# A change to a kernel

A Trainium2 kernel in raw Bass. Each change is traced through the code before it is run; then its result is given, and at the end why.

## The inputs

From the reference program:

~~~python
D_MODEL = 2048
BATCH = 1
SEQ = 512
DEPTH = 1
DEC_BATCH = 8
DEC_SEQ = 4
PAST_LEN = 1024
PAGE_SIZE = 128
N_HEADS = 8
N_KV_HEADS = 2
GQA = N_HEADS // N_KV_HEADS
HEAD_DIM = 128
ATTN_W = N_HEADS * HEAD_DIM
KV_W = N_KV_HEADS * HEAD_DIM
GATE_COLS = 3 * N_HEADS
BLOCK_CMP = 32
STRIDE_CMP = 16
CMP_HID = 256
SEL_BLOCK = 64
TOP_N = 16
WINDOW = 512
Q_BLOCK = 128
CONV_CH = D_MODEL - ATTN_W
CONV_W = 31
IN_COLS = ATTN_W + 6 * KV_W + GATE_COLS + 2 * CONV_CH
D_FF = 5632
FFN_CONV_W = 3
N_MEM = 256
MEM_HEADS = 4
MEM_HEAD_DIM = 128
MEM_W = MEM_HEADS * MEM_HEAD_DIM
ATTN_SCALE = HEAD_DIM ** -0.5
MEM_SCALE = MEM_HEAD_DIM ** -0.5
EPS = 1e-6
kernel_name = 'hymba_nsa_conformer_step'
~~~

## The kernel

This version passes the check below. Parts that the changes do not touch are left out, as marked.

~~~python
from contextlib import ExitStack
import numpy as np
import concourse.bass as bass
from concourse import mybir
F32 = mybir.dt.float32
I32 = mybir.dt.int32
ALU = mybir.AluOpType
ACT = mybir.ActivationFunctionType
AX_X = mybir.AxisListType.X
ds = bass.ds
P = 128
D = 2048
KT = D // P
SEQ = 512
NB, NT = 8, 4
SAMP = NB * NT
TOK = SEQ + SAMP
HALF = TOK // 2
# ... lines 19 to 24 left out
CT = CCH // P
# ... lines 26 to 28 left out
FT = FF // P
FW = 3
# ... lines 31 to 34 left out
BLK, STR, HID = 32, 16, 256
# ... lines 36 to 48 left out
N_QKV = 20
G_COL = ATT + 6 * KVW
GLU = G_COL + GATES
STEPS_GU = FT // 2
KEPT = 3
PARTS = [(FT - 2 * KEPT, 2 * KEPT), (0, 14), (14, 10), (24, 14)]
PRODUCTS = 7
# ... lines 56 to 82 left out
class Chain:
    def __init__(self, eng, sem, base=0):
        self.eng, self.sem, self.n = eng, sem, base
    def tick(self, ins):
        ins.then_inc(self.sem, 1)
        self.n = self.n + 1
    def wait(self):
        self.eng.wait_ge(self.sem, self.n)
    def step(self, ins):
        self.tick(ins)
        self.wait()
def hybrid_step(nc, A, O):
    _, CONST_AT, _ = constants()
    NCONST = max(b for _, b in CONST_AT.values())
    with ExitStack() as ctx:
# ... lines 98 to 101 left out
        XR = sb("xT_region_b", [P, 2 * KT * TOK + 32])
        XT = XR[:, 0:KT * TOK].rearrange("p (a b) -> p a b", a=KT)
        RB = XR[:, KT * TOK + 32:]
        SPILL = nc.dram_tensor("residual_spill", (P, KT * TOK), F32, kind="Internal").ap()
        GATED = nc.dram_tensor("gated_spill", (P, FT * TOK), F32, kind="Internal").ap()
        RC = sb("region_c", [P, N_QKV * TOK])
        RF = sb("region_f", [P, KT * TOK])
        RING = sb("weight_ring", [P, 4, 2048])
        VT = sb("v_tok", [P, 5, 4, DH])
        CST = sb("consts", [P, NCONST])
# ... lines 112 to 118 left out
        RSG = sb("rstd_and_scratch", [P, 2 * TOK])
        RS, SG = RSG[:, 0:TOK], RSG[:, TOK:2 * TOK]
        EX = sb("ext", [P, 2, SEQ + PREV + NB * (PREV + NT)])
# ... lines 122 to 124 left out
        CWT = sb("tile_taps", [P, 2, 35])
        PTB = sb("page_table", [1, NB * PAGES], I32)
        PS = ctx.enter_context(nc.psum_tensor("ps", [P, 8, 512], F32))
# ... lines 128 to 136 left out
        def flat(t, off, *shape, rows=P):
            n = int(np.prod(shape))
            v = t[0:rows, off:off + n]
            names = "abcd"[:len(shape)]
            if len(shape) == 1:
                return v
            return v.rearrange(f"p ({' '.join(names)}) -> p {' '.join(names)}", **dict(zip(names, shape)))
# ... lines 144 to 147 left out
        HTL = flat(RB, 0, KT, TOK)
        C = flat(RC, 0, N_QKV, TOK)
        MIX = flat(RF, 0, KT, TOK)
        PAIR = [PS[:, 2 * j:2 * j + 2, 0:HALF] for j in range(4)]
# ... lines 152 to 167 left out
        KX = [[(flat(XR, 0, STR - 1, 2, WIDE), 0, STR - 1), (flat(RF, 1536, 1, 2, WIDE), STR - 1, STR)],
              [(flat(XR, STR * 2 * WIDE, STR, 2, PAIRS), 0, STR)]]
        def kx_at(half, l):
            rows, l0, _ = KX[half][l >= STR - 1 and half == 0]
            return rows[:, l - l0]
        EXA = EX[:, :, :].rearrange("p a b -> p (a b)")
        SUMR = [EXA[:, HID * s:HID * (s + 1)] for s in range(3)]
# ... lines 175 to 246 left out
        OUT_PAIRS = KT // 2
        GU = OUT_PAIRS
        GU_END = GU + 2 * STEPS_GU
        down_plan, g = [], GU_END
        for f0, n in PARTS:
            down_plan.append((f0, n, g))
# ... lines 253 to 259 stand in the diff
                                       ("mem", 0), ("ffn", 0))):
            NRM[name] = (k, c, n)
            c += n
        ROOTS = {n: k - (k > 1) for n, (k, _, _) in NRM.items()}
        HBASE, c = {}, 0
# ... lines 265 to 270 left out
        for step in range(6):
            PAGE_AT[step] = jobs["pages"] + 2 * step
        for step in (6, 7):
# ... lines 274 to 344 left out
        def w2_job(p_, n):
            kind, half = divmod(p_, 2)
# ... lines 347 to 372 left out
        s_scr = sem("scores_read")
# ... lines 374 to 392 left out
        VTF = VT[:, :, :, :].rearrange("p a b c -> p (a b c)")
# ... lines 394 to 501 left out
        AT = flat(RC, 0, 2 * KEPT, TOK)
        ATS = [flat(RC, 2 * KEPT * TOK + KEPT * HALF * s, KEPT, HALF) for s in range(3)]
        GX = [flat(RC, 7616 + 562 * s, 2 + SEQ + NB * 6) for s in range(2)]
        FC = [flat(RC, 8740 + TOK * s, TOK) for s in range(2)]
        GSV = flat(RC, 9828, FT, 18)
        FP = flat(VTF, 1024, FT, 20)
        HTS = [flat(RF, 2176 * s, 8, HALF) for s in range(3)]
        WS = [flat(RF, 6528, 1024), flat(RF, 7552, 1024), flat(VTF, 0, 1024)]
# ... lines 510 to 512 left out
        EXF = EX[:, :, :].rearrange("p a b -> p (a b)")
# ... lines 514 to 520 left out
        FWT = [flat(RC, 9828 + FT * 18 + HALF // 2 + 20 * s, 20) for s in range(2)]
# ... lines 522 to 524 left out
        for c, (_, n) in enumerate(PARTS):
# ... lines 526 to 530 left out
        s_fc = sem("ffn_conv")
        s_fs = sem("ffn_silu")
        s_fl = sem("ffn_own")
        s_fw = [[sem(f"ffn_weights_loaded{k}{j}") for j in range(2)] for k in range(2)]
        s_prod = sem("ffn_products")
        s_wsum = sem("weight_sums")
        s_tsum = sem("token_sums")
        s_osum = sem("mix_token_sums")
        s_at = sem("ffn_products_gated")
        s_ar = sem("gated_rows_ready")
        s_ats = sem("gated_part_sums")
# ... lines 542 to 559 stand in the diff
        s_dq, DQ0 = s_pn, 96
# ... lines 561 to 566 stand in the diff
        s_quad = sem("quadrants_formed")
        YR = [flat(RC, 2048 * s, D) for s in range(5)]
        SQF = [RS[:, :], VTF[:, 1904:1904 + TOK]]
        XG = ring(0, 4, TOK)
        FRT, FRS = stat(5), stat(5)
        s_fsq = sem("final_squares_ready")
# ... lines 573 to 603 left out
        def s_job(k):
            if jobs["s_cmp"] <= k < end_of("s_cmp"):
                kv, gated = divmod(k - jobs["s_cmp"], 2)
# ... lines 607 to 640 left out
        def ffn_w(k, m, i=None):
            v = RING[:, 2 * k:2 * k + 2, :].rearrange("p j (m i c) -> p j m i c", i=2, c=P)[:, :, 0:m]
            return v if i is None else v[:, :, :, i, :]
        def wsum(ws, k, m):
            return ws[k].rearrange("p (m c) -> p m c", c=P)[:, 0:m, :]
        def prod(k, r):
# ... lines 647 to 659 stand in the diff
            return PS[:, b, QUARTER * n:QUARTER * (n + 1)]
        def steps(eng, n, body, peel=False):
            if peel:
                body(0)
            with eng.Fori(int(peel), n) as i:
# ... lines 665 to 667 left out
        def _(sp):
            sp.dma_start(CST[:, :], A["consts"]).then_inc(s_const, 16)
# ... lines 670 to 717 left out
            for step in range(32):
                p_, r = divmod(step, 8)
                b, pg4 = divmod(r, 2)
                kind, half = divmod(p_, 2)
# ... lines 722 to 846 left out
            def load_down(i, n, gd, rows):
                first = type(i) is int and gd == GU_END
# ... lines 849 to 857 left out
            for c, (f0, n, gd) in enumerate(down_plan):
# ... lines 859 to 863 left out
                if c + 1 < len(PARTS):
                    g0, m, _ = down_plan[c + 1]
# ... lines 866 to 878 left out
        def _(pe):
# ... lines 880 to 1140 left out
            lo, hi = HTL[:, 0:8, :], HTL[:, 8:16, :]
# ... lines 1142 to 1194 left out
            def second_layer(p_):
                kind, half = divmod(p_, 2)
# ... lines 1197 to 1223 left out
            for p_ in range(4):
                kind, half = divmod(p_, 2)
                later = NEXT if half else NEXTW
                for l in range(STR):
# ... lines 1228 to 1231 left out
                    first, last = l == 0, l == STR - 1
                    for f in range(HT):
                        c = slice(f * P, (f + 1) * P)
                        for r in ((0, 1, 2), (2, 1, 0))[f]:
                            if p_ and first:
                                pe.wait_ge(*((s_my, 2 * p_ - 1 + f), (s_yy, 4 * p_ - 3 + 2 * f), (s_yy, 4 * p_ - 2 + 2 * f))[r])
                            lhs = (SUMR[g % 3][:, c], w1[:, l, c], w1[:, STR + l, c])[r]
# ... lines 1239 to 1613 left out
            def first_pair(q):
                lo, hi = HTL[:, 0:8, :], HTL[:, 8:16, :]
# ... lines 1616 to 1636 left out
            def first_up(q):
                lo, hi = HTL[:, 0:8, :], HTL[:, 8:16, :]
                w = ffn_w(1, 8)
                for j in range(2):
                    pe.wait_ge(s_fw[1][j], 16 * (GU // 2 + 1))
# ... lines 1642 to 1646 left out
                product(1, 6, w[:, 1, :, 1, :], HTS[2])
                pe.wait_ge(s_wsum, 4 * q + 3)
                product(1, 3, w[:, 0, :, 1, :], lo[:, :, HALF:TOK])
                product(1, 2, wsum(WS, 1, 8), HTS[1])
                product(1, 4, wsum(WS, 0, 8), HTS[0])
                pe.wait_ge(s_wsum, 4 * q + 4)
# ... lines 1653 to 1669 stand in the diff
                    if m in (2, 3, 5):
                        pe.wait_ge(s_dsum, deep_sum_at(i, base, r, {2: 2, 3: 3, 5: 4}[m]))
                    for t in range(4):
# ... lines 1673 to 1689 stand in the diff
                body_product(0, 3, w[:, 0, :, 1, :], lo[:, :, HALF:TOK])
                pe.wait_ge(s_quad, now[1])
                body_product(0, 4, wsum(WS, 0, 8), HTS[0])
                pe.wait_ge(s_wsum, ws_at + 5)
                body_product(1, 3, v[:, 0, :, 1, :], lo[:, :, HALF:TOK])
                deep_product(i, base, 6, (now[1], now[2], now[2]))
                pe.wait_ge(s_wsum, ws_at + 8)
                deep_product(i, base, 5, (now[2], now[3], now[4]))
                pe.wait_ge(s_quad, now[6])
                body_product(1, 2, wsum(WS, 1, 8), HTS[1])
                pe.wait_ge(s_quad, now[7])
# ... lines 1701 to 1709 stand in the diff
                at = part_tiles[c].rearrange("p (m j) t -> p j m t", j=2)
                if c == 0:
                    a_ready = [(s_at, 6 * (KEPT - 1) + r) for r in (2, 1, 5, 4, 3, 6)]
                else:
                    a_ready = [(s_ald[c - 1], X_DONE + 16)] * 2 + [(s_ats, 2 * (f0 + n))] * 4
                if c + 1 < len(PARTS):
                    with pe.Fori(0, 4) as i:
# ... lines 1717 to 1719 left out
                for i in range(4):
# ... lines 1721 to 1727 left out
                    first, end, _ = late_turned(i)
# ... lines 1729 to 1751 left out
        def _(act):
# ... lines 1753 to 1878 left out
            for p_ in range(4):
                kind, half = divmod(p_, 2)
# ... lines 1881 to 2066 left out
            def half_root(h):
                act.wait_ge(s_nss, 3 - h)
                act.activation(SG[:, h * HALF:(h + 1) * HALF], PS[:, 7 - h, 0:HALF], ACT.Sqrt, bias=cst("eps"), scale=1.0 / D).then_inc(s_rt, 1)
# ... lines 2070 to 2077 left out
            def state_and_silu(i, base, formed, order):
                act.wait_ge(s_quad, at_body(i, base, formed))
                for t in range(2):
                    f = i * 2 + (2 * base + t)
                    act.activation(GSV[:, ds(f, 1), 0:2].rearrange("p o t -> p (o t)"), GX[t][:, SEQ:SEQ + 2], ACT.Copy)
                    act.activation(GSV[:, ds(f, 1), 2:18].rearrange("p o (b t) -> p (o b) t", b=NB),
                                   GX[t][:, 2 + SEQ:].rearrange("p (b t) -> p b t", b=NB)[:, :, 4:6], ACT.Copy)
# ... lines 2085 to 2101 stand in the diff
                with act.Fori(0, 4) as i:
                    for k in range(2):
                        first_product(i, gd + k, k)
            act.activation(FRT[:, 0:1], cst("eps"), ACT.Sqrt)
            ticks_at_last = FFN_TICKS - 32
            def final_square(t):
                act.wait_ge(s_fl, ticks_at_last + 4 * (t // 2 + 1))
# ... lines 2109 to 2112 left out
            for i in range(4):
                first_product(0, gd + 2 * i, 0)
                for t in range(4 * i - 4, 4 * i) if i else ():
                    final_square(t)
                    act.wait_ge(s_fsq, t + 1)
                    act.activation(XT[:, t, :], XT[:, t, :], ACT.Copy, scale=VEC[:, t, 4:5]).then_inc(s_fg, 1)
# ... lines 2119 to 2121 left out
                first, end, job = late_turned(i)
# ... lines 2123 to 2137 left out
        def _(dve):
# ... lines 2139 to 2157 left out
            def weight_sums(i, q, k, m, ws, middle=None):
                w = ffn_w(k, m)
                a11, a12, a21, a22 = w[:, 0, :, 0, :], w[:, 1, :, 0, :], w[:, 0, :, 1, :], w[:, 1, :, 1, :]
                s1, s2, s4 = [wsum(ws, r, m) for r in range(3)]
# ... lines 2162 to 2245 left out
            STEPS = 2 * (2 + 3 + 2 + (CW - 1) + 1 + 1)
            def conv_tiles(i):
                loop = Chain(dve, s_cvl, i * STEPS)
                for t in range(2):
                    ct = i * 2 + t
                    taps, E, S = CWT[:, t, :], ext_p[t], ext_s[t]
# ... lines 2252 to 2254 left out
                    first, second = PAIR[2 * t][:, 0, :], PAIR[2 * t][:, 1, :]
# ... lines 2256 to 2291 left out
            b11, b12, b21, b22 = [HTL[:, 8 * j:8 * j + 8, h * HALF:(h + 1) * HALF] for j in range(2) for h in range(2)]
# ... lines 2293 to 2298 left out
            def input_weight_sums(q, QWS=QWS):
                k, group = q % 2, SGR["qkv"] + q // 2 + 1 if q < QMEM else SGR["mq"]
                top, bottom = RING[:, 2 * k, :], RING[:, 2 * k + 1, :]
                a11, a12, a21, a22 = top[:, 0:1024], top[:, 1024:2048], bottom[:, 0:1024], bottom[:, 1024:2048]
# ... lines 2303 to 2328 left out
            def input_middle(q):
                U2, U3, _ = QU
# ... lines 2331 to 2421 left out
            def operands(p_, l):
                kind, half = divmod(p_, 2)
# ... lines 2424 to 2435 left out
                read = own.n
# ... lines 2437 to 2439 left out
            def outputs_summed(p_):
                kind, half = divmod(p_, 2)
# ... lines 2442 to 2649 left out
            b11, b12 = [MIX[:, CT:KT, h * HALF:(h + 1) * HALF] for h in range(2)]
# ... lines 2651 to 2669 left out
            b21, b22 = [C[:, 0:CT, h * HALF:(h + 1) * HALF] for h in range(2)]
# ... lines 2671 to 2695 left out
            def out_pairs(i):
                loop = Chain(dve, s_fl, i * 8)
# ... lines 2698 to 2728 left out
            b11, b12, b21, b22 = [HTL[:, 8 * j:8 * j + 8, h * HALF:(h + 1) * HALF] for j in range(2) for h in range(2)]
# ... lines 2730 to 2796 left out
            b11, b12, b21, b22 = [HTL[:, 8 * j:8 * j + 8, h * HALF:(h + 1) * HALF] for j in range(2) for h in range(2)]
# ... lines 2798 to 2849 left out
            dve.tensor_tensor(HTS[0], b22, HTS[1], ALU.subtract).then_inc(s_tsum, 1)
            dve.tensor_tensor(HTS[2], b21, HTS[1], ALU.subtract).then_inc(s_tsum, 1)
            dve.wait_ge(s_mst, 32)
            def gate_part(t, src, other):
                e, s_ = GX[t][:, 2:2 + SEQ], GX[t][:, 2 + SEQ:].rearrange("p (b t) -> p b t", b=NB)
                cut = SEQ - HALF
                dve.tensor_tensor(e[:, HALF:SEQ], src[:, 0:cut], other[:, 0:cut], ALU.add)
                return dve.tensor_tensor(s_[:, :, 2:6], src[:, cut:HALF].rearrange("p (b t) -> p b t", b=NB),
                                         other[:, cut:HALF].rearrange("p (b t) -> p b t", b=NB), ALU.add)
            def conv_tile(i, base, t, loop):
                f = i * 2 + (2 * base + t)
                E, S, W = GX[t][:, 0:2 + SEQ], GX[t][:, 2 + SEQ:].rearrange("p (b t) -> p b t", b=NB), FWT[t]
                Y, YS = FC[t][:, 0:SEQ], FC[t][:, SEQ:TOK].rearrange("p (b t) -> p b t", b=NB)
                loop.tick(dve.tensor_copy(W, FP[:, ds(f, 1), :].rearrange("p o c -> p (o c)")))
                loop.step(dve.tensor_copy(S[:, :, 0:2], FP[:, ds(f, 1), 0:16].rearrange("p o (b t) -> p (o b) t", b=NB)))
                loop.tick(dve.tensor_scalar(Y, E[:, 0:SEQ], W[:, 16:17], W[:, 19:20], ALU.mult, ALU.add))
                loop.step(dve.tensor_scalar(YS, S[:, :, 0:NT], W[:, 16:17], W[:, 19:20], ALU.mult, ALU.add))
                for w in range(1, FW):
                    loop.tick(dve.scalar_tensor_tensor(out=Y, in0=E[:, w:w + SEQ], scalar=W[:, 16 + w:17 + w], in1=Y, op0=ALU.mult, op1=ALU.add))
                    ins = dve.scalar_tensor_tensor(out=YS, in0=S[:, :, w:w + NT], scalar=W[:, 16 + w:17 + w], in1=YS, op0=ALU.mult, op1=ALU.add)
                    if w < FW - 1:
                        loop.step(ins)
# ... lines 2872 to 2880 stand in the diff
                if free is not None:
                    dve.wait_ge(s_prod, free)
                dve.tensor_tensor(s1, a21, a22, ALU.add).then_inc(s_dsum, 1)
                dve.wait_ge(s_dsum, deep_sum_at(i, base, r, 1))
                dve.tensor_tensor(s2, s1, a11, ALU.subtract).then_inc(s_dsum, 1)
                dve.tensor_tensor(s3, a11, a21, ALU.subtract).then_inc(s_dsum, 1)
                dve.wait_ge(s_dsum, deep_sum_at(i, base, r, 2))
                dve.tensor_tensor(s4, a12, s2, ALU.subtract).then_inc(s_dsum, 1)
            def first_gate_up():
                gu, q = GU, GU + 1
                loop = Chain(dve, s_fl, OUT_TICKS)
                done(0, gu, 1)
                dve.wait_ge(s_part, gu + 1)
                dve.tensor_tensor(GX[0][:, 2:2 + HALF], prod(0, 1), X1, ALU.add).then_inc(s_quad, 1)
                middle(0, gu, 0)
                gate_part(1, prod(0, 4), U3).then_inc(s_quad, 1)
                done(0, gu, 5)
                sums(0, gu, 4)
                gate_part(0, prod(0, 5), U4).then_inc(s_quad, 1)
                done(0, gu, 6)
                dve.tensor_tensor(GX[1][:, 2:2 + HALF], prod(0, 6), U3, ALU.add).then_inc(s_quad, 1)
# ... lines 2902 to 2906 left out
                lo, hi = slice(0, HALF), slice(HALF, TOK)
                def did(n):
                    dve.wait_ge(s_prod, PRODUCTS * q + n)
                did(2)
                dve.wait_ge(s_part, q + 1)
                dve.tensor_tensor(a0[:, lo], prod(1, 1), X1, ALU.add).then_inc(s_quad, 1)
# ... lines 2913 to 2917 left out
                dve.tensor_tensor(a1[:, lo], prod(1, 6), U3, ALU.add).then_inc(s_quad, 1)
# ... lines 2919 to 2923 left out
                deep_sums(0, 1, 1)
                did(7)
                sums(0, q, 5)
                dve.tensor_tensor(a0[:, hi], prod(1, 5), U4, ALU.add).then_inc(s_quad, 1)
                sums(0, q, 7)
                dve.wait_ge(s_fs, 1)
# ... lines 2930 to 2949 stand in the diff
                    two = blk.rearrange("p (a t) -> p a t", t=Q)
                    a, b, c = DEEP[r][2]
# ... lines 2952 to 2958 stand in the diff
                    own(n + 2)
                    dve.tensor_tensor(two[:, 0:5:4, :], deep_prod(r, 4).unsqueeze(1).broadcast_to([P, 2, Q]), two[:, 5:7, :], ALU.add).then_inc(s_dq, 1)
# ... lines 2961 to 2972 stand in the diff
                    dve.wait_ge(s_fw[0][j], i * 16 + 16 * (GU // 2 + base + 1))
                dve.wait_ge(s_prod, at_body(i, base - 1, 13))
                dve.tensor_tensor(s1g, w[:, 0, :, 1, :], w[:, 1, :, 1, :], ALU.add).then_inc(s_wsum, 1)
                summed(1)
                dve.tensor_tensor(s2, s1g, w[:, 0, :, 0, :], ALU.subtract).then_inc(s_wsum, 1)
                dve.tensor_tensor(w[:, 0, :, 1, :], w[:, 0, :, 0, :], w[:, 0, :, 1, :], ALU.subtract).then_inc(s_wsum, 1)
                deep_blocks(0)
                for j in range(2):
                    dve.wait_ge(s_fw[1][j], i * 16 + 16 * (GU // 2 + base + 1))
                dve.wait_ge(s_prod, at_body(i, base - 1, 14))
                dve.tensor_tensor(s1u, v[:, 0, :, 1, :], v[:, 1, :, 1, :], ALU.add).then_inc(s_wsum, 1)
                dve.tensor_tensor(v[:, 0, :, 1, :], v[:, 0, :, 0, :], v[:, 0, :, 1, :], ALU.subtract).then_inc(s_wsum, 1)
# ... lines 2985 to 2988 left out
                dve.tensor_tensor(w[:, 1, :, 0, :], w[:, 1, :, 0, :], s2, ALU.subtract).then_inc(s_wsum, 1)
                did(5)
                summed(6)
                dve.tensor_tensor(s2, s1u, v[:, 0, :, 0, :], ALU.subtract).then_inc(s_wsum, 1)
                summed(7)
                dve.tensor_tensor(v[:, 1, :, 0, :], v[:, 1, :, 0, :], s2, ALU.subtract).then_inc(s_wsum, 1)
                read(2)
                dve.tensor_tensor(GX[0][:, 2:2 + HALF], of_gate(0), of_gate(1), ALU.add)
                dve.tensor_tensor(U2, bank(0, 2), of_gate(0), ALU.add).then_inc(s_quad, 1)
# ... lines 2998 to 3003 left out
                gate_part(1, bank(0, 4), U3).then_inc(s_quad, 1)
# ... lines 3005 to 3007 left out
                lo, hi = slice(0, HALF), slice(HALF, TOK)
                if kept:
                    dve.wait_ge(s_ast, X_DONE + 16 * (STEPS_GU - KEPT))
                else:
                    dve.wait_ge(s_ast, i * 16 + X_DONE)
                dve.tensor_tensor(a0[:, lo], of_up(0), of_up(1), ALU.add)
# ... lines 3014 to 3020 stand in the diff
                deep_blocks(5)
                read(8)
                gate_part(0, of_gate(5), U4).then_inc(s_quad, 1)
                read(9)
                conv_tile(i, base, 0, loop)
                did(13)
                dve.tensor_tensor(U2, bank(1, 2), of_up(0), ALU.add).then_inc(s_quad, 1)
# ... lines 3028 to 3035 left out
                dve.tensor_tensor(a0[:, hi], of_up(5), U4, ALU.add).then_inc(s_quad, 1)
# ... lines 3037 to 3040 left out
                dve.wait_ge(s_fs, i * 2 + (2 * base + 1))
                dve.tensor_tensor(a1, a1, FC[1], ALU.mult).then_inc(done_, 1)
                dve.wait_ge(s_fs, i * 2 + (2 * base + 2))
                dve.tensor_tensor(a0, a0, FC[0], ALU.mult).then_inc(done_, 1)
                if not kept:
                    return
                t1, t2, t4 = [x[:, ds(i * 1, 1), :].rearrange("p o t -> p (o t)") for x in ATS]
                dve.wait_ge(s_at, i * 6 + 2)
                dve.tensor_tensor(t1, a0[:, hi], a0[:, lo], ALU.subtract).then_inc(s_at, 1)
                dve.tensor_tensor(a0[:, hi], a1[:, hi], a0[:, hi], ALU.subtract).then_inc(s_at, 1)
                dve.wait_ge(s_at, i * 6 + 3)
                dve.tensor_tensor(t2, a1[:, hi], t1, ALU.subtract).then_inc(s_at, 1)
# ... lines 3053 to 3060 stand in the diff
            dve.wait_ge(s_xs, XS0 + 32)
            for c, (f0, n, gd) in enumerate(down_plan[:-1]):
                def down(i):
                    loop = Chain(dve, s_fl, i * 8 + (DOWN_TICKS + 32 * c))
                    for k in range(2):
                        weight_sums(i, gd + k, k, n // 2, WS)
# ... lines 3067 to 3073 left out
            for i in range(4):
                loop = Chain(dve, s_fl, FFN_TICKS - 32 + 8 * i)
# ... lines 3076 to 3078 left out
                first, end, job = late_turned(i)
# ... lines 3080 to 3102 left out
        def _(pool):
# ... lines 3104 to 3149 left out
            pool.wait_ge(s_fw[0][0], 16)
            pool.dma_start(XR[:, 0:MID], SPILL[:, 0:MID]).then_inc(s_xb, 16)
            pool.wait_ge(s_so, 4)
            pool.wait_ge(s_fw[0][1], 16)
            pool.dma_start(XR[:, MID:KT * TOK], SPILL[:, MID:KT * TOK]).then_inc(s_xb, 16)
            for k, dst in enumerate((KMT, VMT)):
                pool.wait_ge(s_mke, k + 1)
                store(O[10 + k][0, 0].rearrange("(a p) h d -> p a (h d)", p=P), dst, s_mst)
            pool.wait_ge(s_mst, 32)
            for n, o in (("cache_k_win", 16), ("cache_v_win", 17)):
                store(O[o][0, :, 0:WIN - NT], A[n][0, :, NT:WIN])
            store(O[18][0, :, 0:PREV - NT, :], A["state_conv"][0, :, NT:PREV, :])
            pool.wait_ge(s_xs, XS0 + 16)
# ... lines 3163 to 3169 stand in the diff
                pool.tensor_tensor(t1, b12, b11, ALU.subtract).then_inc(s_hd, 1)
                pool.wait_ge(s_hd, HD0 + 3 * n + 1)
# ... lines 3172 to 3178 stand in the diff
            for c in range(1, len(PARTS)):
                at = part_tiles[c].rearrange("p (m j) t -> p j m t", j=2)
                pool.wait_ge(s_ald[c - 1], X_DONE + 16)
                for m in range(PARTS[c][1] // 2):
                    b11, b12, b21, b22 = [at[:, j, m, h * HALF:(h + 1) * HALF] for j in range(2) for h in range(2)]
# ... lines 3184 to 3190 stand in the diff
                    pool.tensor_tensor(b12, b22, b12, ALU.subtract).then_inc(s_ats, 1)
                    pool.wait_ge(s_ats, n + 2)
                    pool.tensor_tensor(t4, b21, t2, ALU.subtract).then_inc(s_ats, 1)
            turned(pool, end_of("ffs"))
            store(O[9][0, 0], FSR[0:2, :], s_fss)
# ... lines 3196 to 3215 left out
def kernel(**inputs):
# ... lines 3217 to 3219 left out
    consts, _, gate_rows = constants()
# ... lines 3221 to 3230 left out
~~~

## The check

Each version is built for the chip and then run in the instruction-level simulator with its race detector on. The run must end, and the outputs must be finite and agree with the reference within bounds. A version can fail by a data race, a semaphore race, a deadlock, NaN or inf, wrong values, a read of memory that it has not written, or a refusal by the build. The simulator fills memory that was never written with NaN and refuses most reads of bytes that still belong to an earlier tile.

## Change 1, to the kernel above

~~~diff
--- before.py
+++ after.py
@@ -253,7 +253,8 @@
             g += 8
         FFN_PAIRS = g
         OUT_TICKS = 4 * OUT_PAIRS
-        DOWN_TICKS = OUT_TICKS + 14 * STEPS_GU
+        FIVE = STEPS_GU - KEPT - 1
+        DOWN_TICKS = OUT_TICKS + 14 * (KEPT + 1) + 10 * FIVE
         FFN_TICKS = DOWN_TICKS + 32 * len(PARTS)
         NRM, c = {}, 0
         for k, (name, n) in enumerate((("mix", 0), ("lnmu", 8), ("lnvar", 8), ("gconv", 8), ("gattn", 0),
@@ -542,18 +543,23 @@
         s_ald, s_ast, s_fss = s_x[0:3], s_x[4], s_mst
         X_DONE, MST_DONE = 16, 32
         QUARTER = HALF // 2
-        DEEP = {0: (0, 0, (0, 1, 2)), 1: (1, 0, (3, 4, 5)), 6: (1, 1, (2, 3, 4)), 5: (1, 0, (5, 6, 7))}
-        DEEP_AT = {0: 0, 1: 2, 6: 8, 5: 10}
-        ORDER = (0, 1, 6, 5)
+        DEEP = {0: (0, 0, (0, 1, 2)), 1: (1, 0, (3, 4, 5)), 6: (1, 1, (2, 3, 4)), 5: (1, 0, (5, 6, 7)), 4: (0, 0, (2, 3, 4))}
+        DEEP_AT = {0: 0, 1: 2, 6: 8, 5: 10, 4: 12}
+        ORDER = (0, 1, 6, 5, 4)
+        FIVE_BANK = [{2: 6, 3: 7}, {3: 0, 2: 1}]
         B_BANK = [{2: 6, 3: 7, 4: 0}, {3: 1, 2: 0, 4: 3}]
-        HDEEP = {r: [flat(XR, 1632 * n + 544 * t, 4, QUARTER) for t in range(3)] for n, r in enumerate(ORDER)}
+        HDEEP = {r: [flat(XR, 1632 * n + 544 * t, 4, QUARTER) for t in range(3)] for n, r in enumerate(ORDER[:4])}
+        HDEEP[4] = [flat(RC, 2 * TOK + 544 * t, 4, QUARTER) for t in range(4)]
         SPARE = 2 * KEPT * TOK + 3 * KEPT * HALF
         WEVEN = [flat(XR, 6528 + 512 * t, 4, P) for t in range(4)]
         WODD = [flat(RC, SPARE + 952, 4, P), flat(W2[:, :, :, :].rearrange("p a b c -> p (a b c)"), 0, 4, P),
                 flat(VTF, 1904, 4, P), flat(EXF, 4 * HALF, 4, P)]
         THIRD = RING[:, 3, :].rearrange("p (m i c) -> p m i c", i=2, c=P)[:, 0:4, 0, :]
         WDEEP = {0: WEVEN, 6: WEVEN, 1: WODD, 5: WODD[:2] + [THIRD] + WODD[3:]}
-        DBLK = {0: CST[:, P:P + 7 * QUARTER], 1: RSG[:, 0:7 * QUARTER], 6: RSG[:, 0:7 * QUARTER], 5: flat(RC, SPARE, 7 * QUARTER)}
+        WFOUR = [flat(RC, 2 * TOK + 2176 + 512 * t, 4, P) for t in range(3)]
+        WDEEP[4] = WFOUR[:2] + [flat(VTF, 0, 8, P)[:, 0:4, :], WFOUR[2]]
+        U2J, U3J, U4J = EXF[:, 0:TOK], EXF[:, TOK:2 * TOK], flat(RC, 2 * TOK + 2176 + 1536, TOK)
+        DBLK = {4: RSG[:, 0:7 * QUARTER], 0: CST[:, P:P + 7 * QUARTER], 1: RSG[:, 0:7 * QUARTER], 6: RSG[:, 0:7 * QUARTER], 5: flat(RC, SPARE, 7 * QUARTER)}
         DX = flat(RC, 9828 + FT * 18, QUARTER)
         s_dsum, DSUM0 = s_ex, 96
         s_dx, DX0 = s_my, 8
@@ -561,6 +567,7 @@
         s_hd, HD0 = s_nm, 8
         s_xs, XS0 = s_w2, 32
         s_dg, DG0 = s_sc, 32
+        s_tap, TAP0 = s_scr, 32
         s_xr, XR0 = s_kmr[0], 64
         PART_SKIP = 2 * (STEPS_GU - 1)
         s_part = sem("partial_copied")
@@ -647,13 +654,24 @@
             return PS[:, (7 * k + r) % 8, 0:HALF]
         def at_body(i, base, n):
             return i * (2 * PRODUCTS) + (PRODUCTS * (GU + 2 * base) + n)
+        def joint_at(i, base, per, n):
+            if base <= 1 or base == FIVE:
+                return i * (5 * per) + (5 * per * (base - 1) + n)
+            return i * (4 * per) + (5 * per * FIVE + 4 * per * (base - FIVE - 1) + n)
         def deep_sum_at(i, base, r, n):
-            return i * 16 + (DSUM0 + 16 * (base - 1) + 4 * ORDER.index(r) + n)
+            return joint_at(i, base, 4, DSUM0 + 4 * ORDER.index(r) + n)
+        def deep_weights(r):
+            if r == 4:
+                a, b = wsum(WS, 0, 8), wsum(WS, 2, 8)
+            else:
+                j, half, _ = DEEP[r]
+                a, b = [ffn_w(k, 8)[:, j, :, half, :] for k in range(2)]
+            return a[:, 0:4, :], a[:, 4:8, :], b[:, 0:4, :], b[:, 4:8, :]
         def deep_slot(r, m):
             return DEEP[r][2][m // 3], m % 3
         def deep_operand(r):
-            if r == 6:
-                return HTS[2]
+            if r in (4, 6):
+                return HTS[0 if r == 4 else 2]
             return HTL[:, 8 * min(r, 1):8 * min(r, 1) + 8, HALF:TOK] if r == 5 else HTL[:, 8 * r:8 * r + 8, 0:HALF]
         def deep_prod(r, m):
             b, n = deep_slot(r, m)
@@ -1653,17 +1671,17 @@
                 product(1, 5, wsum(WS, 2, 8), hi[:, :, HALF:TOK])
             h_ready = [(s_h, HBASE["ffn"] + 8), (s_h, HBASE["ffn"] + 16), (s_tsum, 2), (s_tsum, 1), (s_tsum, 3), (s_tsum, 4)]
             def deep_product(i, base, r, before):
-                j, half, _ = DEEP[r]
-                w, v = ffn_w(0, 8), ffn_w(1, 8)
-                a11, a12, a22 = w[:, j, 0:4, half, :], w[:, j, 4:8, half, :], v[:, j, 4:8, half, :]
+                j = DEEP[r][0]
+                a11, a12, _, a22 = deep_weights(r)
                 b = deep_operand(r)
                 b11, t3, b21, b22 = [b[:, 4 * h:4 * h + 4, c * QUARTER:(c + 1) * QUARTER] for h in range(2) for c in range(2)]
                 s1, s2, s3, s4 = WDEEP[r]
-                t1, t2, t4 = HDEEP[r]
+                t1, t2, t4 = HDEEP[r][:3]
+                t3 = HDEEP[r][3] if r == 4 else t3
                 pairs = [(a11, b11), (a12, b21), (s2, t2), (s3, t3), (s1, t1), (s4, b22), (a22, t4)]
                 for k in range(2):
                     pe.wait_ge(s_fw[k][j], i * 16 + 16 * (GU // 2 + base + 1))
-                pe.wait_ge(s_hd, HD0 + 13 + ORDER.index(r))
+                pe.wait_ge(s_hd, HD0 + (16 if r == 4 else 17 + ORDER.index(r)))
                 for m, (lhs, rhs) in enumerate(pairs):
                     if m % 3 == 0:
                         pe.wait_ge(s_quad, before[m // 3])
@@ -1673,17 +1691,37 @@
                         mm = pe.matmul(deep_prod(r, m), lhs[:, t, :], rhs[:, t, :], start=(t == 0), stop=(t == 3))
                     if m >= 5:
                         mm.then_inc(s_prod, 1)
-            def body_product(k, r, lhs, rhs):
+            def body_product(k, r, lhs, rhs, banks=B_BANK):
                 for t in range(8):
-                    mm = pe.matmul(PS[:, B_BANK[k][r], 0:HALF], lhs[:, t, :], rhs[:, t, :], start=(t == 0), stop=(t == 7))
+                    mm = pe.matmul(PS[:, banks[k][r], 0:HALF], lhs[:, t, :], rhs[:, t, :], start=(t == 0), stop=(t == 7))
                 mm.then_inc(s_prod, 1)
-            def gate_up(i, base=0):
+            def five(i, first=False):
+                lo = HTL[:, 0:8, :]
+                last, now = [[at_body(i, b - 1, n) for n in range(15)] for b in range(2)]
+                ws_at = i * 8 + 4 * GU
+                w, v = ffn_w(0, 8), ffn_w(1, 8)
+                deep_product(i, 0, 0, (last[8], last[9], last[10]) if first else (last[6], last[6], last[9]))
+                deep_product(i, 0, 1, (last[13], last[14], last[14]) if first else (last[9], last[9], last[9]))
+                pe.wait_ge(s_wsum, ws_at + 2)
+                body_product(0, 2, wsum(WS, 1, 8), HTS[1], FIVE_BANK)
+                pe.wait_ge(s_wsum, ws_at + 3)
+                body_product(0, 3, w[:, 0, :, 1, :], lo[:, :, HALF:TOK], FIVE_BANK)
+                pe.wait_ge(s_wsum, ws_at + 5)
+                pe.wait_ge(s_quad, now[1])
+                body_product(1, 3, v[:, 0, :, 1, :], lo[:, :, HALF:TOK], FIVE_BANK)
+                pe.wait_ge(s_wsum, ws_at + 6)
+                body_product(1, 2, wsum(WS, 1, 8), HTS[1], FIVE_BANK)
+                deep_product(i, 0, 6, (now[1], now[2], now[2]))
+                pe.wait_ge(s_wsum, ws_at + 8)
+                deep_product(i, 0, 5, (now[2], now[3], now[4]))
+                deep_product(i, 0, 4, (now[7], now[7], now[7]))
+            def gate_up(i, base=0, after_five=False):
                 lo = HTL[:, 0:8, :]
                 last, now = [[at_body(i, base - 1 + b, n) for n in range(15)] for b in range(2)]
                 ws_at = i * 8 + (4 * (GU + 2 * base))
                 w, v = ffn_w(0, 8), ffn_w(1, 8)
-                deep_product(i, base, 0, (last[10], last[11], last[11]))
-                deep_product(i, base, 1, (last[13], last[14], last[14]))
+                deep_product(i, base, 0, (last[6], last[6], last[9]) if after_five else (last[10], last[11], last[11]))
+                deep_product(i, base, 1, (last[9], last[9], last[9]) if after_five else (last[13], last[14], last[14]))
                 pe.wait_ge(s_wsum, ws_at + 2)
                 body_product(0, 2, wsum(WS, 1, 8), HTS[1])
                 pe.wait_ge(s_wsum, ws_at + 3)
@@ -1701,9 +1739,11 @@
                 body_product(1, 4, wsum(WS, 2, 8), HTS[0])
             first_pair(GU)
             first_up(GU + 1)
-            with pe.Fori(1, STEPS_GU - KEPT) as i:
-                gate_up(i)
-            with pe.Fori(0, KEPT) as i:
+            five(1, first=True)
+            with pe.Fori(2, FIVE + 1) as i:
+                five(i)
+            gate_up(0, STEPS_GU - KEPT, after_five=True)
+            with pe.Fori(1, KEPT) as i:
                 gate_up(i, STEPS_GU - KEPT)
             pe.wait_ge(s_quad, PRODUCTS * GU_END)
             for c, (f0, n, gd) in enumerate(down_plan):
@@ -2085,17 +2125,49 @@
                 for n, t in enumerate(order):
                     act.wait_ge(s_fc, i * 2 + (2 * base + n + 1))
                     act.activation(FC[t], FC[t], ACT.Silu).then_inc(s_fs, 1)
+            def first_copied(i, base, r, read):
+                act.wait_ge(s_prod, at_body(i, base, DEEP_AT[r] + 1))
+                act.wait_ge(s_quad, read)
+                act.activation(DX, deep_prod(r, 0), ACT.Copy).then_inc(s_dx, 1)
+            def first_taps(i, base):
+                act.wait_ge(s_quad, at_body(i, base, 13))
+                for t in (1, 0):
+                    f = i * 2 + (2 * base + t)
+                    S = GX[t][:, 2 + SEQ:].rearrange("p (b t) -> p b t", b=NB)
+                    YS = FC[t][:, SEQ:TOK].rearrange("p (b t) -> p b t", b=NB)
+                    act.activation(FC[t][:, 0:SEQ], GX[t][:, 0:SEQ], ACT.Identity, bias=FWT[t][:, 19:20], scale=FWT[t][:, 16:17])
+                    act.activation(YS, S[:, :, 0:NT], ACT.Identity, bias=FWT[t][:, 19:20], scale=FWT[t][:, 16:17]).then_inc(s_tap, 1)
+                for t in (1, 0):
+                    f = i * 2 + (2 * base + t)
+                    act.activation(GSV[:, ds(f, 1), 0:2].rearrange("p o t -> p (o t)"), GX[t][:, SEQ:SEQ + 2], ACT.Copy)
+                    act.activation(GSV[:, ds(f, 1), 2:18].rearrange("p o (b t) -> p (o b) t", b=NB),
+                                   GX[t][:, 2 + SEQ:].rearrange("p (b t) -> p b t", b=NB)[:, :, 4:6], ACT.Copy)
+            def silus(i, base):
+                for n, t in enumerate((1, 0)):
+                    act.wait_ge(s_fc, i * 2 + (2 * base + n + 1))
+                    act.activation(FC[t], FC[t], ACT.Silu).then_inc(s_fs, 1)
+            def five(i, tail=True):
+                first_copied(i, 0, 0, at_body(i, -1, 9))
+                if tail:
+                    first_taps(i, -1)
+                first_copied(i, 0, 1, at_body(i, 0, 1))
+                if tail:
+                    silus(i, -1)
+                first_copied(i, 0, 6, at_body(i, 0, 2))
+                first_copied(i, 0, 5, at_body(i, 0, 7))
+                first_copied(i, 0, 4, at_body(i, 0, 8))
             def gate_up(i, base=0):
-                for r, read in ((0, at_body(i, base - 1, 8)), (1, at_body(i, base, 1)), (6, at_body(i, base, 2)), (5, at_body(i, base, 7))):
-                    act.wait_ge(s_prod, at_body(i, base, DEEP_AT[r] + 1))
-                    act.wait_ge(s_quad, read)
-                    act.activation(DX, deep_prod(r, 0), ACT.Copy).then_inc(s_dx, 1)
+                for r, read in ((0, at_body(i, base - 1, 9)), (1, at_body(i, base, 1)), (6, at_body(i, base, 2)), (5, at_body(i, base, 7))):
+                    first_copied(i, base, r, read)
                 state_and_silu(i, base, 9, (1, 0))
             first_product(0, GU, 0)
             first_product(0, GU + 1, 1)
             state_and_silu(0, 0, PRODUCTS, (0, 1))
-            with act.Fori(1, STEPS_GU - KEPT) as i:
-                gate_up(i)
+            five(1, tail=False)
+            with act.Fori(2, FIVE + 1) as i:
+                five(i)
+            first_taps(0, FIVE)
+            silus(0, FIVE)
             with act.Fori(0, KEPT) as i:
                 gate_up(i, STEPS_GU - KEPT)
             for _, _, gd in down_plan[:-1]:
@@ -2872,9 +2944,8 @@
                     else:
                         ins.then_inc(s_fc, 1)
             def deep_sums(i, base, r, free=None):
-                j, half, _ = DEEP[r]
-                w, v = ffn_w(0, 8), ffn_w(1, 8)
-                a11, a12, a21, a22 = w[:, j, 0:4, half, :], w[:, j, 4:8, half, :], v[:, j, 0:4, half, :], v[:, j, 4:8, half, :]
+                j = DEEP[r][0]
+                a11, a12, a21, a22 = deep_weights(r)
                 s1, s2, s3, s4 = WDEEP[r]
                 for k in range(2):
                     dve.wait_ge(s_fw[k][j], i * 16 + 16 * (GU // 2 + base + 1))
@@ -2930,20 +3001,20 @@
                 dve.tensor_tensor(a0, a0, FC[0], ALU.mult).then_inc(s_ar, 1)
                 dve.wait_ge(s_fs, 2)
                 dve.tensor_tensor(a1, a1, FC[1], ALU.mult).then_inc(s_ar, 1)
-            def gate_up(i, base=0, kept=False, last=False):
-                loop = Chain(dve, s_fl, i * 14 + (OUT_TICKS + 14 * base))
-                ws_at = i * 8 + (4 * (GU + 2 * base))
-                Q = QUARTER
-                c0 = DBLK[0]
-                gate0, up0 = c0[:, Q:3 * Q], c0[:, 3 * Q:5 * Q]
+            Q = QUARTER
+            def of_gate(r):
+                return DBLK[r][:, Q:3 * Q]
+            def of_up(r):
+                return DBLK[r][:, 3 * Q:5 * Q]
+            def waits_of(i, base):
                 def did(n):
                     dve.wait_ge(s_prod, at_body(i, base, n))
                 def read(n):
                     dve.wait_ge(s_quad, at_body(i, base, n))
                 def own(n):
-                    dve.wait_ge(s_dq, i * 12 + (DQ0 + 12 * (base - 1) + n))
+                    dve.wait_ge(s_dq, joint_at(i, base, 3, DQ0 + n))
                 def summed(n):
-                    dve.wait_ge(s_wsum, ws_at + n)
+                    dve.wait_ge(s_wsum, i * 8 + (4 * (GU + 2 * base) + n))
                 def deep_blocks(r):
                     n = 3 * ORDER.index(r)
                     blk = DBLK[r]
@@ -2952,7 +3023,7 @@
                     m56 = bass.AP(PS, 512 * b + 2 * Q, [[8 * 512, P], [512 * (c - b) - 2 * Q, 2], [1, Q]])
                     m12 = PS[:, a, Q:3 * Q].rearrange("p (a t) -> p a t", a=2)
                     did(DEEP_AT[r] + 1)
-                    dve.wait_ge(s_dx, i * 4 + (DX0 + 4 * (base - 1) + ORDER.index(r) + 1))
+                    dve.wait_ge(s_dx, joint_at(i, base, 1, DX0 + ORDER.index(r) + 1))
                     dve.tensor_tensor(two[:, 1:6:4, :], m12, DX.unsqueeze(1).broadcast_to([P, 2, Q]), ALU.add).then_inc(s_dq, 1)
                     own(n + 1)
                     dve.tensor_tensor(blk[:, 6 * Q:7 * Q], deep_prod(r, 3), blk[:, 5 * Q:6 * Q], ALU.add).then_inc(s_dq, 1)
@@ -2961,12 +3032,104 @@
                     own(n + 3)
                     did(DEEP_AT[r] + 2)
                     dve.tensor_tensor(two[:, 2:4, :], m56, two[:, 0:7:6, :], ALU.add).then_inc(s_quad, 1)
+                return did, read, summed, deep_blocks
+            LO, HI = slice(0, HALF), slice(HALF, TOK)
+            U2S, U3S, U4S = [[x[:, LO], x[:, HI]] for x in (U2J, U3J, U4J)]
+            def quadrants(i, base):
+                _, read, _, deep_blocks = waits_of(i, base)
+                read(9)
+                dve.tensor_tensor(U4J, DBLK[4][:, Q:5 * Q], U2J, ALU.add).then_inc(s_quad, 1)
+                gate_part(1, of_gate(4), U3S[0]).then_inc(s_quad, 1)
+                dve.tensor_tensor(AT[:, 1, HI], of_up(4), U3S[1], ALU.add).then_inc(s_quad, 1)
+                read(10)
+                gate_part(0, of_gate(5), U4S[0]).then_inc(s_quad, 1)
+                dve.tensor_tensor(AT[:, 0, HI], of_up(5), U4S[1], ALU.add).then_inc(s_quad, 1)
+            def later_taps(i, base):
+                for n, t in enumerate((1, 0)):
+                    loop = Chain(dve, s_fl, i * 10 + (OUT_TICKS + 14 + 10 * (base - 1) + 4 + 3 * n))
+                    E, S, W = GX[t][:, 0:2 + SEQ], GX[t][:, 2 + SEQ:].rearrange("p (b t) -> p b t", b=NB), FWT[t]
+                    Y, YS = FC[t][:, 0:SEQ], FC[t][:, SEQ:TOK].rearrange("p (b t) -> p b t", b=NB)
+                    dve.wait_ge(s_tap, i * 2 + (TAP0 + 2 * (base - 1) + n + 1))
+                    for w in range(1, FW):
+                        loop.tick(dve.scalar_tensor_tensor(out=Y, in0=E[:, w:w + SEQ], scalar=W[:, 16 + w:17 + w], in1=Y, op0=ALU.mult, op1=ALU.add))
+                        ins = dve.scalar_tensor_tensor(out=YS, in0=S[:, :, w:w + NT], scalar=W[:, 16 + w:17 + w], in1=YS, op0=ALU.mult, op1=ALU.add)
+                        if w < FW - 1:
+                            loop.step(ins)
+                        else:
+                            ins.then_inc(s_fc, 1)
+            def gated(i, base):
+                dve.wait_ge(s_quad, at_body(i, base, 14))
+                for n, t in enumerate((1, 0)):
+                    dve.wait_ge(s_fs, i * 2 + (2 * base + n + 1))
+                    dve.tensor_tensor(AT[:, t, :], AT[:, t, :], FC[t], ALU.mult).then_inc(s_ar, 1)
+            def five(i, tail=True):
+                did, read, summed, deep_blocks = waits_of(i, 0)
+                w, v = ffn_w(0, 8), ffn_w(1, 8)
+                s1g, s1u, s2 = wsum(WS, 0, 8), wsum(WS, 2, 8), wsum(WS, 1, 8)
+                if tail:
+                    waits_of(i, -1)[3](4)
+                    deep_sums(i, 0, 1, at_body(i, -1, 12))
+                    quadrants(i, -1)
+                for j in range(2):
+                    dve.wait_ge(s_fw[0][j], i * 16 + 16 * (GU // 2 + 1))
+                dve.wait_ge(s_prod, at_body(i, -1, 14))
+                dve.tensor_tensor(s1g, w[:, 0, :, 1, :], w[:, 1, :, 1, :], ALU.add).then_inc(s_wsum, 1)
+                summed(1)
+                dve.tensor_tensor(s2, s1g, w[:, 0, :, 0, :], ALU.subtract).then_inc(s_wsum, 1)
+                dve.tensor_tensor(w[:, 0, :, 1, :], w[:, 0, :, 0, :], w[:, 0, :, 1, :], ALU.subtract).then_inc(s_wsum, 1)
+                deep_blocks(0)
+                for j in range(2):
+                    dve.wait_ge(s_fw[1][j], i * 16 + 16 * (GU // 2 + 1))
+                dve.tensor_tensor(s1u, v[:, 0, :, 1, :], v[:, 1, :, 1, :], ALU.add).then_inc(s_wsum, 1)
+                dve.tensor_tensor(v[:, 0, :, 1, :], v[:, 0, :, 0, :], v[:, 0, :, 1, :], ALU.subtract).then_inc(s_wsum, 1)
+                if tail:
+                    later_taps(i, -1)
+                did(4)
+                summed(2)
+                dve.tensor_tensor(w[:, 1, :, 0, :], w[:, 1, :, 0, :], s2, ALU.subtract).then_inc(s_wsum, 1)
+                did(5)
+                summed(6)
+                dve.tensor_tensor(s2, s1u, v[:, 0, :, 0, :], ALU.subtract).then_inc(s_wsum, 1)
+                deep_blocks(1)
+                if tail:
+                    gated(i, -1)
+                dve.tensor_tensor(U2S[0], PS[:, FIVE_BANK[0][2], 0:HALF], of_gate(0), ALU.add).then_inc(s_quad, 1)
+                did(6)
+                read(3)
+                dve.tensor_tensor(U3S[0], PS[:, FIVE_BANK[0][3], 0:HALF], U2S[0], ALU.add).then_inc(s_quad, 1)
+                deep_sums(i, 0, 6, at_body(i, 0, 2))
+                summed(7)
+                dve.tensor_tensor(v[:, 1, :, 0, :], v[:, 1, :, 0, :], s2, ALU.subtract).then_inc(s_wsum, 1)
+                did(8)
+                dve.tensor_tensor(U2S[1], PS[:, FIVE_BANK[1][2], 0:HALF], of_up(0), ALU.add).then_inc(s_quad, 1)
+                read(5)
+                dve.tensor_tensor(U3S[1], PS[:, FIVE_BANK[1][3], 0:HALF], U2S[1], ALU.add).then_inc(s_quad, 1)
+                summed(8)
+                deep_sums(i, 0, 5, at_body(i, 0, 4))
+                read(2)
+                dve.wait_ge(s_ast, i * 16 + X_DONE)
+                dve.tensor_tensor(GX[0][:, 2:2 + HALF], of_gate(0), of_gate(1), ALU.add)
+                dve.tensor_tensor(AT[:, 0, LO], of_up(0), of_up(1), ALU.add)
+                loop = Chain(dve, s_fl, i * 10 + (OUT_TICKS + 14 - 10))
+                for t in (1, 0):
+                    f = i * 2 + t
+                    loop.tick(dve.tensor_copy(FWT[t], FP[:, ds(f, 1), :].rearrange("p o c -> p (o c)")))
+                    loop.tick(dve.tensor_copy(GX[t][:, 2 + SEQ:].rearrange("p (b t) -> p b t", b=NB)[:, :, 0:2],
+                                              FP[:, ds(f, 1), 0:16].rearrange("p o (b t) -> p (o b) t", b=NB)))
+                deep_blocks(6)
+                read(7)
+                dve.tensor_tensor(GX[1][:, 2:2 + HALF], of_gate(6), U3S[0], ALU.add)
+                dve.tensor_tensor(AT[:, 1, LO], of_up(6), U3S[1], ALU.add)
+                deep_sums(i, 0, 4)
+                deep_sums(i, 1, 0, at_body(i, 0, 10))
+                deep_blocks(5)
+            def gate_up(i, base=0, kept=False, last=False):
+                loop = Chain(dve, s_fl, i * 14 + (OUT_TICKS + 14 + 10 * FIVE + 14 * (base - FIVE - 1)))
+                c0 = DBLK[0]
+                gate0, up0 = c0[:, Q:3 * Q], c0[:, 3 * Q:5 * Q]
+                did, read, summed, deep_blocks = waits_of(i, base)
                 def bank(k, r):
                     return PS[:, B_BANK[k][r], 0:HALF]
-                def of_gate(r):
-                    return DBLK[r][:, Q:3 * Q]
-                def of_up(r):
-                    return DBLK[r][:, 3 * Q:5 * Q]
                 w, v = ffn_w(0, 8), ffn_w(1, 8)
                 s1g, s1u, s2 = wsum(WS, 0, 8), wsum(WS, 2, 8), wsum(WS, 1, 8)
                 for j in range(2):
@@ -3014,7 +3177,7 @@
                 deep_blocks(6)
                 read(7)
                 dve.tensor_tensor(GX[1][:, 2:2 + HALF], of_gate(6), U3, ALU.add).then_inc(s_dg, 1)
-                dve.wait_ge(s_dg, i * 1 + (DG0 + base))
+                dve.wait_ge(s_dg, i * 1 + (DG0 + base - FIVE))
                 conv_tile(i, base, 1, loop)
                 if not last:
                     deep_sums(i, base + 1, 0, at_body(i, base, 10))
@@ -3053,8 +3216,14 @@
                 dve.wait_ge(s_at, i * 6 + 5)
                 dve.tensor_tensor(t4, a1[:, lo], t2, ALU.subtract).then_inc(s_at, 1)
             first_gate_up()
-            with dve.Fori(1, STEPS_GU - KEPT) as i:
-                gate_up(i)
+            five(1, tail=False)
+            with dve.Fori(2, FIVE + 1) as i:
+                five(i)
+            waits_of(0, FIVE)[3](4)
+            deep_sums(0, FIVE + 1, 1, at_body(0, FIVE, 12))
+            quadrants(0, FIVE)
+            later_taps(0, FIVE)
+            gated(0, FIVE)
             with dve.Fori(0, KEPT - 1) as i:
                 gate_up(i, STEPS_GU - KEPT, kept=True)
             gate_up(KEPT - 1, STEPS_GU - KEPT, kept=True, last=True)
@@ -3163,7 +3332,7 @@
             pool.wait_ge(s_h, HBASE["ffn"] + 16)
             pool.wait_ge(s_tsum, 4)
             quarters = {}
-            for n, r in enumerate(ORDER):
+            for n, r in enumerate(ORDER[:4]):
                 b = deep_operand(r)
                 quarters[r] = b11, b12, b21, b22 = [b[:, 4 * h:4 * h + 4, c * QUARTER:(c + 1) * QUARTER] for h in range(2) for c in range(2)]
                 t1, t2, t4 = HDEEP[r]
@@ -3172,7 +3341,15 @@
                 pool.tensor_tensor(t2, b22, t1, ALU.subtract).then_inc(s_hd, 1)
                 pool.wait_ge(s_hd, HD0 + 3 * n + 2)
                 pool.tensor_tensor(t4, b21, t2, ALU.subtract).then_inc(s_hd, 1)
-            for r, n in zip(ORDER, (8, 9, 10, 14)):
+            b11, b12, b21, b22 = [HTS[0][:, 4 * h:4 * h + 4, c * QUARTER:(c + 1) * QUARTER] for h in range(2) for c in range(2)]
+            t1, t2, t4, t3 = HDEEP[4]
+            pool.tensor_tensor(t1, b12, b11, ALU.subtract).then_inc(s_hd, 1)
+            pool.tensor_tensor(t3, b22, b12, ALU.subtract).then_inc(s_hd, 1)
+            pool.wait_ge(s_hd, HD0 + 13)
+            pool.tensor_tensor(t2, b22, t1, ALU.subtract).then_inc(s_hd, 1)
+            pool.wait_ge(s_hd, HD0 + 15)
+            pool.tensor_tensor(t4, b21, t2, ALU.subtract).then_inc(s_hd, 1)
+            for r, n in zip(ORDER[:4], (8, 9, 10, 14)):
                 _, b12, _, b22 = quarters[r]
                 pool.wait_ge(s_prod, at_body(0, 0, n))
                 pool.tensor_tensor(b12, b22, b12, ALU.subtract).then_inc(s_hd, 1)
@@ -3184,7 +3361,7 @@
                     t1, t2, t4 = [x[:, m, :] for x in part_sums[c]]
                     n = 4 * (PARTS[c][0] // 2 + m)
                     if c == 1:
-                        pool.wait_ge(s_prod, PRODUCTS * (GU_END + m + 1))
+                        pool.wait_ge(s_prod, PRODUCTS * (GU_END + m + 1) - 4)
                     pool.tensor_tensor(t1, b12, b11, ALU.subtract).then_inc(s_ats, 1)
                     pool.wait_ge(s_ats, n + 1)
                     pool.tensor_tensor(t2, b22, t1, ALU.subtract).then_inc(s_ats, 1)
~~~

### Trace

1. The diff, hunk by hunk.
- Tick constants: `FIVE = STEPS_GU - KEPT - 1`, `DOWN_TICKS`.
- Tables: `DEEP[4]`, `DEEP_AT[4] = 12`, a five-entry `ORDER`, `FIVE_BANK`, `HDEEP[4]`, `WFOUR`, `WDEEP[4]`, `U2J/U3J/U4J` and `DBLK[4]`, over RC, EXF, VTF and RSG.
- `s_tap` on `s_scr` from 32.
- `joint_at`, `deep_weights`, `deep_operand(4)`.
- PE: `deep_product` with a fourth token sum, `body_product` with a bank table, new `five`, loops re-split.
- ACT: `first_copied`, `first_taps`, `silus`, `five`.
- DVE: `deep_sums` through `deep_weights`; `waits_of`, `quadrants`, `later_taps`, `gated`, `five`; `s_dg` rebased.
- Pool: four more sums on `s_hd`; a wait lowered by 4.

2. Sizes. TOK = 544, HALF = 272, QUARTER = 136, FT = 44, STEPS_GU = 22, so FIVE = 18 and GU = 8. Body 0 is the first one, bodies 1 to 18 are `five`, 19 to 21 are `gate_up`. RC columns: AT[0:2] ends at 1088, `HDEEP[4]` is 1088 to 3264, `WFOUR` 3264 to 4800, `U4J` 4800 to 5344; SPARE begins at 3264 + 2448 = 5712. No new ranges overlap. EXF: the two J buffers end at 1088, where `WODD[3]` begins at 4*HALF = 1088. These are disjoint.

3. s_fl ticks. Body 0 gives 2 tiles of 7 = 14. A `five` body gives 4 copies plus 2 times 3. For i = 1 the copies start at OUT+14; for i = 2 `later_taps(i, -1)` starts at 20+OUT+14-20+4 = OUT+18, and n = 1 adds 3. Body 19 starts at OUT+14+180, and `DOWN_TICKS` adds 56+180. The counts agree.

4. `joint_at`. With per = 4: body 1 through `five(1)` gives 20-20+n = n; `deep_sums(i, 1, 0)` at i = 18 gives 360+n; `deep_sums(0, 19, 1)` takes the other branch, 360+0+n. The same value is met from both sides. Issue order of the sums is 0, 1, 6, 5, 4, which is `ORDER`. s_dx and s_dq follow the same order. Closed.

5. s_prod in `five`: deep 0 gives 1, 2; deep 1 gives 3, 4; body (0,2) 5; (0,3) 6; (1,3) 7; (1,2) 8; deep 6 gives 9, 10; deep 5 11, 12; deep 4 13, 14. `DEEP_AT` matches.
s_quad: block 0 is 1, block 1 is 2, U2S[0] 3, U3S[0] 4, U2S[1] 5, U3S[1] 6, block 6 is 7, block 5 is 8, block 4 is 9, `quadrants` 10 to 14. That totals 14.

6. PSUM banks. Is a bank rewritten before it is read? (1,3) goes to bank 0 after `now[1]`; (1,2) goes to bank 1, also read by block 0. Deep 6 takes 2, 3, 4 after now[1], now[2], now[2]. Deep 5 takes 5, 6, 7 after now[2], now[3], now[4]; 6 and 7 were read by the U2S[0] and U3S[0] additions. Deep 4 takes 2, 3, 4 after `now[7]`. The next deep 0 waits last[6] for banks 0 and 1 (U2S[1], U3S[1]) and last[9] for bank 2. Deep 1 waits last[9]. Each closes by its named wait.

7. s_wsum, DVE side, numbered inside a body:
- `s1g` gives 1.
- `s2 = s1g - w[0,:,0]` gives 2.
- `w[:, 0, :, 1, :]` gives 3.
- `s1u` gives 4.
- `v[:, 0, :, 1, :]` gives 5.
- `w[:, 1, :, 0, :]` minus s2 gives 6.
- after `did(5)` and `summed(6)`, `dve.tensor_tensor(s2, s1u, v[:, 0, :, 0, :], ALU.subtract)` gives 7.
- `v[:, 1, :, 0, :]` minus s2, behind `summed(7)`, gives 8.
DVE's base is i*8 + 4*8, and PE's `ws_at = i * 8 + 4 * GU` is the same number.

8. PE side against this. (0,2) reads WS[1] after ws_at+2: the gate s2, right. (0,3) waits 3: right. (1,3) waits 5: right. Then `pe.wait_ge(s_wsum, ws_at + 6)` precedes `body_product(1, 2, wsum(WS, 1, 8), HTS[1], FIVE_BANK)`. Its stationary operand is WS[1] holding the up difference, whose write is increment 7. At i = 1, ws_at = 40: PE passes at 46, while the write of WS[1] raises the count to 47.

9. Does some other wait order that read? PE's earlier waits in the body are deep 0 and 1 (s_fw, s_hd, s_quad of the last body, s_dsum), s_wsum 2, 3, 5, and `now[1]`. `now[1]` is block 0's last increment, which DVE issues before s1u. The s_dsum values for deep 0 and 1 come from sums issued earlier still. The first wait on ws_at+8 stands before deep 5, after the product. The old body ran (1,2) after `s_wsum, ws_at + 8`, so it had cover that the moved product lacks. In the other direction, DVE's `did(5)` protects only the gate product (0,2); it does not hold the write away from product 8.

10. Can the other order be hidden by the queue? PE and DVE are separate engines that synchronise only through semaphores, as the Trainium skill's architecture overview states. Products 6 and 7 delay PE in time, but no semaphore orders the WS[1] write against the (1,2) weight loads. If the load comes early, the up product uses the gate difference, which is finite.

11. Remaining places. `s3` of r = 4 writes WS[2][0:4] over a21; PE drops a21 with `_`, and the next s1u follows `s_prod` 14. `WFOUR` reuse is covered by that same wait. Pool sums: t1 13, t3 14, t2 15, t4 16; PE waits 16 for r = 4 and 17 + index for the others, which matches. Those counts close.

12. ACT: `first_taps` waits quad 13, written after `gated` of the body before, so FC is free. The GSV reads precede the silus, and DVE waits `s_fs` before it rewrites GX. DX is rewritten after quads 9, 1, 2, 7, 8, each after its reader. AT LO is rewritten after `s_ast`. Whether `s_scr` ends at 32 and what the weight loader waits on stand in left-out lines.

13. Weighing. All counts close except one wait: the up product 2 waits 6 where its operand is increment 7. It is met in the first `five` body, independent of the left-out lines and with no circular wait. The detector should report an unordered DVE write and PE read of WS[1] in SBUF. The forecast is a data race.

Verdict before the run: it fails with a data race (chance of passing: 4 in 100).

### Result

The version failed with a data race.

~~~text
RaceCondition: Single-core race (core 0)
READ(region_f) without proper synchronization with prior op WRITE(region_f) which is DVE instruction #1726, but this READ is only synchronized with DVE instructions through #1725.
Prior Instruction I-15058 : DVE TensorTensor wait:S[weight_sums]>=46 out=[dt.float32@region_f_set+7552:[[8704, 128], [1, 1024]]] in=[dt.float32@v_tok_set:[[2560, 128], [1, 1024]], dt.float32@weight_ring_set+4096:[[8192, 128], [256, 8], [1, 128]]] op=AluOpType.subtract  update:S[weight_sums]++1
Current Instruction I-8578 :  PE Matmult wait:S[weight_sums]>=46 out=[dt.float32@ps_set+512:[[4096, 128], [1, 272]]] in=[dt.float32@region_f_set+2176:[[8704, 128], [1, 272]], dt.float32@region_f_set+7552:[[8704, 128], [1, 128]]] start_tensor_calc=True stop_tensor_calc=False tile_size=(128, 128) tile_position=(0, 0) 
~~~

## Trying a fix

Step 9 already found this: the write I-15058 (DVE #1726, region_f+7552, WS[1]) and the read I-8578 (PE, into ps+512, bank 1) both wait only for weight_sums 46. The write raises it to 47, so the product must wait for increment 7.

~~~diff
--- before.py
+++ after.py
@@ -1710,5 +1710,5 @@
                 pe.wait_ge(s_quad, now[1])
                 body_product(1, 3, v[:, 0, :, 1, :], lo[:, :, HALF:TOK], FIVE_BANK)
-                pe.wait_ge(s_wsum, ws_at + 6)
+                pe.wait_ge(s_wsum, ws_at + 7)
                 body_product(1, 2, wsum(WS, 1, 8), HTS[1], FIVE_BANK)
                 deep_product(i, 0, 6, (now[1], now[2], now[2]))
~~~

At 47 the up difference in WS[1] is complete before PE loads it. DVE reaches increment 7 after `did(5)` and `summed(6)`, and product 5 stands three products before this one, so no circle arises. The other `s_wsum` waits in `five` match their writes. What remains is a fault hidden behind the first: the start of `s_scr` and the weight loader's waits stand in left-out lines. The printed counts close, so a pass is more likely. Chance of passing: 85 in 100.

The patched version failed with a data race.

~~~text
RaceCondition: Single-core race (core 0)
WRITE(rstd_and_scratch) without proper synchronization with prior op READ(rstd_and_scratch) which is DVE instruction #1744, but this WRITE is only synchronized with DVE instructions through #1741.
Prior Instruction I-15100 : DVE TensorTensor wait:S[x_loaded_then_gated4]>=32 out=[dt.float32@region_c_set+7618:[[10880, 128], [1, 272]]] in=[dt.float32@consts_set+264:[[1108, 128], [1, 272]], dt.float32@rstd_and_scratch_set+136:[[1088, 128], [1, 272]]] op=AluOpType.add 
Current Instruction I-15108 : DVE TensorTensor wait:S[cmp_middle_copied]>=11 out=[dt.float32@rstd_and_scratch_set+136:[[1088, 128], [544, 2], [1, 136]]] in=[dt.float32@ps_set+1160:[[4096, 128], [1, 272]], dt.float32@region_c_set+10620:[[10880, 128], [0, 2], [1, 136]]] op=AluOpType.add  update:S[probs_scaled]++1
~~~

### A second try, on top of the first

The first fault is gone: DVE is now past its WS[1] write, #1726, and a second fault that the first hid shows. I-15100 (#1744) is `GX[0][:, 2:2 + HALF] = of_gate(0) + of_gate(1)`, reading block 1 in RSG at +136. I-15108 is the first addition of `deep_blocks(6)`, whose `DBLK[6]` is the same RSG. It waits for its ACT copy (cmp_middle_copied 8+3 = 11), which does not cover #1744. The last wait that covers DVE work is for sum 2 of `deep_sums(i, 0, 5)`, #1741; sums 3 and 4 are #1742 and #1743. The new `five` sets this off: the read counts nothing, and its four counted copies are never waited for. A repair must wait for them before block 6; `loop.n` already holds that count. The other block 1 and block 4 reads have later waits.

~~~diff
--- before.py
+++ after.py
@@ -3117,4 +3117,5 @@
                     loop.tick(dve.tensor_copy(GX[t][:, 2 + SEQ:].rearrange("p (b t) -> p b t", b=NB)[:, :, 0:2],
                                               FP[:, ds(f, 1), 0:16].rearrange("p o (b t) -> p (o b) t", b=NB)))
+                loop.wait()
                 deep_blocks(6)
                 read(7)
~~~

The fourth copy raises `s_fl` to base plus 4, after both additions that read block 1, so the wait orders them before block 6 in every `five` body. It adds no increment, and all that it awaits comes earlier on DVE, so no deadlock follows. Block 4's write over block 6 is already covered by the waits in `deep_sums(i, 0, 4)`. The risk is a further hidden race in the new tail, or in left-out lines such as the weight loader. Chance of passing: 77 in 100.

The patched version passed the check.

The check passed, so both accesses are ordered. The patch cures them; `loop.wait()` also holds block 6 until the four copies are complete. The patched version was not run on a chip. The second cause says the copies "are never waited for": they are not before block 6, but `loop.step` in the next `later_taps` waits for a count that includes them. Nor must a repair wait for all four: the first copy already comes after both additions, so a wait for its count would order them too.

## Why change 1 failed

Two rules decide the case, both from the code's counts and the messages. A reader on another engine must be ordered after its own operand's write, by a wait for a count that includes that write's increment or through another wait that covers it. The old body's up product had that from its wait for `ws_at + 8`.

The bytes of a buffer shared by several blocks may be rewritten only behind a wait or an explicit drain that covers their last readers. In `five` the additions that read block 1 carry no increment, so a later counted instruction has to stand for them; the fourth copy, into `GX[0]`, does, once `loop.wait()` waits for it.

For the first fault a chip is exposed too: the Trainium skill's architecture overview says engines run in parallel, ordered only by semaphores, and calls unsynchronised access to the same memory a real hazard. An early weight load would give finite wrong products. How often that happens is not run. For the second fault the run shows only that the detector found no order. There a later DVE write follows a DVE read, with five DVE instructions between them. The Trainium skill's PSUM page calls that engine's queue strict FIFO, so the message does not show that a chip would go wrong there.

The trace in hindsight. The forecast was right, by the right cause. Steps 7 to 9 decided it and hold.

Step 12 left the starting value of `s_scr` and the weight loader's waits to left-out lines; the patched version passed with them as they are. The trace checked the reuse of PSUM banks but never that of RSG, which `DBLK` shares among blocks 1, 6 and 4, and there the second fault lay. Step 13's claim that all counts close except one wait was therefore not enough: the additions that read block 1 carry no count at all, so a tally of increments passes over them. The first message could not show this, since the run ended before block 6 was reached.

To carry over. When a product is moved earlier among weight sums that share one buffer, number every increment in the writer's issue order and check that the reader waits for at least the count raised by the write of its own operand, or is ordered after that write by another wait; the count of the previous user's last step is too low. Then list the reads that carry no increment, and check that a wait or an explicit drain covers each before the bytes it reads are rewritten, even on the same engine.
